# A change to a kernel

A Trainium2 kernel in Tile. Each change is traced through the code before it is run; then its result is given, and at the end why.

## The inputs

From the reference program:

~~~python
D_MODEL = 1024
BATCH = 1
SEQ = 1024
DEPTH = 1
CHUNK = 64
PLE_DIM = 256
HG_HEADS = 4
HG_DK = 128
HG_DV = (D_MODEL // 2) // HG_HEADS
HG_WIDTH = HG_HEADS * HG_DV
ML_HEADS = 4
ML_DV = (D_MODEL // 2) // ML_HEADS
ML_DQK = ML_DV // 2
ML_WIDTH = ML_HEADS * ML_DV
MIX_WIDTH = HG_WIDTH + ML_WIDTH
CONV_K = 4
D_FF = ((8 * D_MODEL + 3 * 256 - 1) // (3 * 256)) * 256
ALPHA = float((2 * DEPTH) ** 0.25)
BETA = float((8 * DEPTH) ** -0.25)
LN_EPS = 1e-5
RMS_EPS = 1e-6
ML_I_BIAS = -2.0
ML_F_BIAS_LO = 3.0
ML_F_BIAS_HI = 6.0
PROJ_SIZES = (
    HG_HEADS * HG_DK,
    HG_HEADS * HG_DK,
    HG_WIDTH,
    HG_WIDTH,
    ML_HEADS * ML_DQK,
    ML_HEADS * ML_DQK,
    ML_WIDTH,
    ML_WIDTH,
    ML_HEADS,
    ML_HEADS,
)
PROJ_WIDTH = sum(PROJ_SIZES)
kernel_name = "hymba_hgrn2_mlstm_deepnorm_block"
_first_inputs = setup_inputs
_narrow_inputs = setup_inputs
~~~

The reference program's inputs, by name, type and shape:

~~~text
x: float32 [1, 1024, 1024]
p: float32 [1, 1, 1024, 256]
w_in: float32 [1, 1024, 3592]
b_in: float32 [1, 3592]
hg_lb_logits: float32 [2, 512]
ml_conv_w: float32 [1, 4, 512]
ml_conv_b: float32 [1, 512]
hg_norm_g: float32 [1, 512]
ml_norm_g: float32 [1, 512]
w_out: float32 [1, 1024, 1024]
ln1_g: float32 [1, 1024]
ln1_b: float32 [1, 1024]
w_ffn_gate: float32 [1, 1024, 2816]
w_ffn_up: float32 [1, 1024, 2816]
w_ffn_down: float32 [1, 2816, 1024]
ln2_g: float32 [1, 1024]
ln2_b: float32 [1, 1024]
ple_w_proj: float32 [1, 256, 1024]
ple_w_gate: float32 [1, 1024, 1024]
ple_b_gate: float32 [1, 1024]
~~~

## The kernel

This version passes the check below.

~~~python
from contextlib import ExitStack
import numpy as np
import concourse.bass as bass
import concourse.tile as tile
from concourse import mybir
from concourse._compat import with_exitstack
F32 = mybir.dt.float32
F32R = mybir.dt.float32r
U8 = mybir.dt.uint8
AF = mybir.ActivationFunctionType
OP = mybir.AluOpType
AX = mybir.AxisListType
PSUM = bass.MemoryType.PSUM
DRAM = bass.MemoryType.DRAM
P = 128
S = 1024
D = 1024
NC = 8
KT = 8
DFF = 2816
NF = DFF // P
HB = 512
EARLY = 5
KORD = (4, 5, 6, 7, 0, 1, 2, 3)
LEVELS = (1, 2, 4, 8, 16, 32, 64)
ALPHA = 2.0 ** 0.25
LN_EPS = 1e-5
RMS_EPS = 1e-6
NEG = -1e30
class Ctx:
    pass
@with_exitstack
def block_kernel(ctx, tc, a, out):
    g = Ctx()
    g.tc, g.nc, g.a, g.out = tc, tc.nc, a, out
    nc = tc.nc
    g.act, g.dve, g.pool, g.pe, g.sp = nc.scalar, nc.vector, nc.gpsimd, nc.tensor, nc.sync
    consts = ctx.enter_context(tc.tile_pool(name="consts", bufs=1))
    dram = ctx.enter_context(tc.tile_pool(name="dram", bufs=1, space=DRAM))
    xt = ctx.enter_context(tc.tile_pool(name="xt", bufs=4))
    mp = ctx.enter_context(tc.tile_pool(name="mp", bufs=16))
    g.hv_d = dram.tile([NC, P, 512], F32, name="hv_d")
    g.mv_d = dram.tile([NC, P, 512], F32, name="mv_d")
    g.mq_d = dram.tile([NC, P, 4, P], F32, name="mq_d")
    g.x1_d = dram.tile([NC, P, D], F32, name="x1_d")
    g.pp_d = dram.tile([NC, P, D], F32, name="pp_d")
    g.h_d = dram.tile([NF, P, S], F32, name="h_d")
    def const(name, p_=consts):
        t = p_.tile(list(a[name].shape), F32, name="c_" + name, bufs=1)
        g.sp.dma_start(t, a[name])
        return t
    def big(name):
        return xt.tile([P, KT, HB], F32R, tag="big", bufs=4, name=name)
    def mtile(name):
        return mp.tile([P, HB], F32, tag="m", bufs=16, name=name)
    def split(hi, lo, raw):
        g.act.copy(hi, raw)
        g.dve.tensor_sub(lo, raw, hi.bitcast(F32))
    def mm3(acc, lhs, rhs, first, last):
        (lh, ll), (rh, rl) = lhs, rhs
        g.pe.matmul(acc, lh, rh, start=first, stop=False)
        g.pe.matmul(acc, lh, rl, start=False, stop=False)
        g.pe.matmul(acc, ll, rh, start=False, stop=last)
    def weights(pool_, width, nraw, nhl):
        def wtile(src, n=1024):
            raw = pool_.tile([P, width], F32, name="wraw", bufs=nraw)
            g.sp.dma_start(raw[:, :n], src)
            hl = pool_.tile([P, 2, width], F32R, name="whl", bufs=nhl)
            hi, lo = hl[:, 0], hl[:, 1]
            split(hi[:, :n], lo[:, :n], raw[:, :n])
            return hi, lo
        return wtile
    g.const, g.big, g.mtile, g.split, g.mm3, g.weights = const, big, mtile, split, mm3, weights
    g.m8 = consts.tile([P, 8], F32)
    g.dve.memset(g.m8, -0.5)
    def ln_rows(y, p_):
        st = p_.tile([P, 2, 6], F32, name="st6")
        for s in range(2):
            g.dve.bn_stats(st[:, s], y[:, s * HB:(s + 1) * HB])
        mv = p_.tile([P, 4], F32, name="mvs")
        g.dve.bn_aggr(mv[:, 0:2], st)
        ve, rs = mv[:, 2:3], mv[:, 3:4]
        g.dve.tensor_scalar(ve, mv[:, 1:2], LN_EPS, None, op0=OP.add)
        g.pool.tensor_tensor(rs, ve, g.m8[:, :1], op=OP.pow)
        g.dve.tensor_scalar(y, y, mv[:, 0:1], rs, op0=OP.subtract, op1=OP.mult)
    g.ln_rows = ln_rows
    g.mix = {}
    g.mp = mp
    with tc.tile_pool(reuse_waits="tile", name="wp", bufs=3) as wp:
        g.wp = wp
        g.wtile = weights(wp, 1056, 2, 3)
        with ExitStack() as es:
            mixers(g, es)
        ff = ExitStack()
        g.psC = ff.enter_context(tc.tile_pool(reuse_waits="tile", name="psC", bufs=8, space=PSUM))
        g.fw = ff.enter_context(tc.tile_pool(reuse_waits="tile", name="fw", bufs=4, side="right"))
        g.fh = ff.enter_context(tc.tile_pool(reuse_waits="tile", name="fh", bufs=7, side="right"))
        g.fs = ff.enter_context(tc.tile_pool(reuse_waits="tile", name="fs", bufs=6, side="right"))
        with ExitStack() as es:
            out_proj(g, es)
    with ff:
        with ExitStack() as es:
            ffn_up(g, es)
    with ExitStack() as es:
        ffn_down(g, es)
def mixers(g, es):
    a, act, dve, pool, pe, sp = g.a, g.act, g.dve, g.pool, g.pe, g.sp
    wtile, mm3, split, mtile = g.wtile, g.mm3, g.split, g.mtile
    kc = es.enter_context(g.tc.tile_pool(reuse_waits="tile", name="kc", bufs=1))
    mx = es.enter_context(g.tc.tile_pool(reuse_waits="tile", name="mx", bufs=2))
    ps = es.enter_context(g.tc.tile_pool(reuse_waits="tile", name="psA", bufs=1, space=PSUM))
    def bank(tag, shape, name):
        return ps.tile(shape, F32, tag=tag, bufs={"ft": 2, "hg": 3, "ml": 3}[tag], name=name)
    xh, xl = [], []
    for b in range(2):
        xh.append(g.big("xh"))
        xl.append(g.big("xl"))
    warm = mx.tile([P, HB], F32, name="st", bufs=2)
    dve.memset(warm, 0.0)
    wb = bank("hg", [P, 512], "warm")
    for _ in range(2):
        pe.matmul(wb, warm[:, :P], warm, start=True, stop=True)
    gts = kc.tile([P, NC, 8], F32)
    accs = [bank(("ml", "ft", "ft", "hg", "hg", "hg", "ml", "ml")[t], [P, 512], f"tok{t}") for t in range(NC)]
    def xs(t, k):
        tt = slice((t % 4) * P, (t % 4 + 1) * P)
        return xh[t // 4][:, k, tt], xl[t // 4][:, k, tt]
    def ws(hl, k, n):
        return tuple(w[:, (k % 4) * n:(k % 4 + 1) * n] for w in hl[k // 4])
    mvg, xraw = [], []
    for k in range(KT):
        kk, q = divmod(k, 4)
        if q == 0:
            wr = g.wp.tile([P, 1056], F32, name="wraw", bufs=2)
            hl = g.wp.tile([P, 2, 1056], F32R, name="whl", bufs=3)
            mvg.append((hl[:, 0], hl[:, 1], wr))
        cs = slice(q * 264, (q + 1) * 264)
        sp.dma_start(wr[:, cs], a["wt0"][:, kk, cs])
        for b in range(2):
            raw = mtile("xraw")
            sp.dma_start(raw, a["xT"][:, k, b * HB:(b + 1) * HB])
            xraw.append(raw)
    for k in range(KT):
        kk, q = divmod(k, 4)
        cs = slice(q * 264, (q + 1) * 264)
        hi, lo, wr = mvg[kk]
        (dve.tensor_copy if k == 0 else act.copy)(hi[:, cs], wr[:, cs])
        dve.tensor_sub(lo[:, cs], wr[:, cs], hi[:, cs].bitcast(F32))
        for b in range(2):
            raw = xraw[2 * k + b]
            (dve.tensor_copy if k == 0 else act.copy)(xh[b][:, k], raw)
            dve.tensor_sub(xl[b][:, k], raw, xh[b][:, k].bitcast(F32))
        for t in range(NC):
            mm3(accs[t][:, :264], xs(t, k), ws([m[:2] for m in mvg], k, 264), k == 0, k == KT - 1)
    btok = kc.tile([P, 520], F32)
    def load_btok(off, n):
        src = a["btok"]
        sp.dma_start(btok[:, :n], bass.AP(tensor=src.tensor, offset=src.offset + off, ap=[[0, P], [1, n]]))
    load_btok(0, 520)
    fbias = g.const("fbias", kc)
    convw = g.const("convw", kc)
    convb = g.const("convb", kc)
    g.ident = ident = g.const("ident")
    causal = g.const("causal", kc)
    eye4 = g.const("eye4", kc)
    lbl = g.const("lbl", kc)
    normg = g.const("normg", kc)
    g.ln1c = g.const("ln1c")
    def stage(nm):
        return mx.tile([P, HB], F32, name="st", bufs=2)
    def put_tok(c, acc, off, n, dst, new=stage):
        vs = new("vs")
        dve.tensor_add(vs[:, :256], acc[:, :256], btok[:, off:off + 256])
        act.dma_start(dst, vs[:, 0:256])
    conv0 = wtile(a["wf"][8])
    for t in range(NC):
        dve.tensor_add(gts[:, t], accs[t][:, 256:264], btok[:, 256:264])
    for t in range(NC):
        put_tok(t, accs[t], 0, 264, g.mv_d[t, :, 0:256], mtile)
    streams = []
    def pump():
        for st in list(streams):
            if next(st, "end") == "end":
                streams.remove(st)
    def finish(st, until="end"):
        while next(st, "end") not in ("end", until):
            pass
        if until == "end" and st in streams:
            streams.remove(st)
    def tok_group(nm, off, dst, d0):
        hl = [wtile(a[nm][:, kk], 1024) for kk in range(2)]
        for t0 in range(0, NC, 2):
            acc = bank("ft", [P, 2, 256], "ft")
            for t in range(2):
                for k in range(KT):
                    mm3(acc[:, t], xs(t0 + t, k), ws(hl, k, 256), k == 0, k == KT - 1)
                if t == 0:
                    pump()
            vs = mx.tile([P, 2, 256], F32, name="st", bufs=2)
            dve.tensor_add(vs, acc, btok[:, None, off:off + 256].to_broadcast([P, 2, 256]))
            act.dma_start(dst[t0:t0 + 2, :, d0:d0 + 256].rearrange("t p n -> p t n"), vs)
            pump()
    def f_tile(i, evac, w=None):
        hi, lo = (t[:, :1024].rearrange("p (k f) -> p k f", k=KT) for t in w or wtile(a["wf"][i]))
        for b in range(2):
            acc = bank("ft", [P, 512], "ft")
            for k in range(KT):
                mm3(acc, (hi[:, k], lo[:, k]), (xh[b][:, k], xl[b][:, k]), k == 0, k == KT - 1)
                if k == 3:
                    pump()
            evac(b, acc)
            pump()
    sm = {}
    for nm in ("ab", "en", "u1", "cr", "lf", "ig"):
        sm[nm] = kc.tile([P, NC, 4], F32, name="gp_" + nm)
    z = gts[:, :, 4:8]
    ab, en, u1, cr = sm["ab"], sm["en"], sm["u1"], sm["cr"]
    dve.scalar_tensor_tensor(ab, z, -1.0, z, op0=OP.mult, op1=OP.max)
    act.activation(en, ab, AF.Exp, scale=-1.0)
    dve.tensor_scalar(u1, en, 1.0, None, op0=OP.add)
    act.activation(ab, u1, AF.Ln)
    dve.scalar_tensor_tensor(cr, u1, -1.0, en, op0=OP.add, op1=OP.subtract)
    dve.reciprocal(u1, u1)
    dve.tensor_mul(cr, cr, u1)
    dve.tensor_sub(ab, ab, cr)
    dve.scalar_tensor_tensor(sm["lf"], z, 0.0, ab, op0=OP.min, op1=OP.subtract)
    dve.tensor_copy(sm["ig"], gts[:, :, 0:4])
    nfb = kc.tile([P, 4], F32)
    dve.tensor_scalar(nfb, fbias[:, 0:4], -1.0, None, op0=OP.mult)
    lb = kc.tile([P, 4], F32)
    omlb = kc.tile([P, 4], F32)
    le = kc.tile([P, 4, 2], F32)
    lm = kc.tile([P, 4], F32)
    dve.tensor_max(lm, lbl[:, :, 0], lbl[:, :, 1])
    for r in range(2):
        dve.tensor_sub(le[:, :, r], lbl[:, :, r], lm)
    act.activation(le, le, AF.Exp)
    dve.tensor_add(lm, le[:, :, 0], le[:, :, 1])
    dve.reciprocal(lm, lm)
    dve.tensor_mul(lb, le[:, :, 0], lm)
    dve.tensor_mul(omlb, le[:, :, 1], lm)
    up = kc.tile([P, 3 + HB], F32, tag="early", name="upad")
    for j in range(4):
        def conv_evac(b, acc):
            if b == 0:
                dve.memset(up[:, 0:3], 0.0)
            else:
                dve.tensor_copy(up[:, 0:3], up[:, HB:HB + 3])
            act.activation(up[:, 3:3 + HB], acc, AF.Identity, bias=fbias[:, 8 + j:9 + j], scale=1.0)
            r = stage("st")
            dve.tensor_scalar(r, up[:, 0:HB], convw[:, j, 0:1], convb[:, j:j + 1], op0=OP.mult, op1=OP.add)
            for k in range(1, 4):
                dve.scalar_tensor_tensor(r, up[:, k:k + HB], convw[:, j, k:k + 1], r,
                                         op0=OP.mult, op1=OP.add)
            act.activation(r, r, AF.Silu)
            act.dma_start(g.mq_d[4 * b:4 * b + 4, :, j].rearrange("c p t -> p c t"),
                          r.rearrange("p (c t) -> p c t", c=4))
        f_tile(8 + j, conv_evac, None if j else conv0)
    tok_group("wt1", 264, g.mv_d, 256)
    def staged(nm, n=512):
        t = g.wp.tile([P, 1056], F32, name="wraw", bufs=2)
        sp.dma_start(t[:, :n], a[nm].rearrange("p h t -> p (h t)"))
        return t[:, :n].rearrange("p (h t) -> p h t", t=P)
    sel = kc.tile([P, 2, P], F32R)
    selr = staged("sel")
    dve.tensor_copy(sel, selr[:, 0:2])
    lhsD = [kc.tile([P, P], F32R, name=f"lhsD{i}") for i in range(2)]
    wrow = [kc.tile([P, P], F32R, name=f"wrow{i}") for i in range(2)]
    for i in range(2):
        dve.tensor_copy(lhsD[i], selr[:, 2])
        dve.tensor_copy(wrow[i], selr[:, 3])
    ind = staged("ind")
    rhsD = [kc.tile([P, 4, P], F32R, tag="early", name="rhsD")] * 2
    dve.tensor_copy(rhsD[0], ind)
    rcol = [kc.tile([64, P], F32, name=f"rcol{i}") for i in range(2)]
    for i in range(2):
        dve.memset(rcol[i], 0.0)
    lvl = kc.tile([P, 7, 256], U8)
    for l0, l1 in ((0, 4), (4, 7)):
        n = (l1 - l0) * 256
        raw = g.wp.tile([P, 1056], F32, name="wraw", bufs=2)
        rv = raw[:, :n].rearrange("p (l t) -> p l t", t=256)
        sp.dma_start(rv, a["lvl"][:, l0:l1])
        dve.tensor_copy(lvl[:, l0:l1], rv)
    ones_row = kc.tile([4, P], F32)
    dve.memset(ones_row, 1.0)
    Cst = kc.tile([P, 2, 129], F32)
    dve.memset(Cst, 0.0)
    mst = [kc.tile([4, 1], F32, name=f"mst{i}") for i in range(2)]
    dve.memset(mst[0], 0.0)
    mixT = g.mix
    for k in (4, 5, 6, 7, 0, 1, 2, 3):
        for b in range(2):
            mixT[k, b] = mtile(f"mix{k}")
    def rms(tag, views, scale_r):
        sq = mx.tile([P, 4, P], F32, name="sq", bufs=1)
        for sl, v in views:
            act.activation(sq[:, sl], v, AF.Square)
        ss = mx.tile([P, 4], F32, name="ss" + tag)
        dve.tensor_reduce(ss, sq, axis=AX.X, op=OP.add)
        if scale_r is not None:
            dve.tensor_mul(ss, ss, scale_r)
            dve.tensor_mul(ss, ss, scale_r)
        dve.tensor_scalar(ss, ss, 1.0 / P, RMS_EPS, op0=OP.mult, op1=OP.add)
        rs = mx.tile([P, 4], F32, name="rs" + tag)
        pool.tensor_tensor(rs, ss, g.m8[:, :4], op=OP.pow)
        if scale_r is not None:
            dve.tensor_mul(rs, rs, scale_r)
        on = mx.tile([P, 4, P], F32, name="on" + tag, bufs=1)
        for sl, v in views:
            n = len(range(4)[sl])
            dve.tensor_mul(on[:, sl], v, rs[:, sl][:, :, None].to_broadcast([P, n, P]))
        return on
    def mlstm(c):
        i = c % 2
        qk = mx.tile([P, 4, P], F32, name="mqk")
        sp.dma_start(qk, g.mq_d[c])
        v = mx.tile([P, 4, 129], F32, name="mv")
        sp.dma_start(v[:, :, 0:P], g.mv_d[c].rearrange("p (h d) -> p h d", h=4))
        dve.memset(v[:, :, P:P + 1], 1.0)
        pg = bank("ml", [P, 2, P], "pg")
        pe.transpose(pg[0:4, 0], sm["ig"][:, c], ident)
        pe.transpose(pg[0:4, 1], sm["lf"][:, c], ident)
        mprev, mnew = mst[i], mst[1 - i]
        def row(nm, dt=F32, bufs=1):
            return mx.tile([4, P], dt, name=nm, bufs=bufs)
        gg = row("g")
        dve.tensor_tensor_scan(gg, ones_row, pg[0:4, 1], 0.0, op0=OP.mult, op1=OP.add)
        ar = row("ar")
        dve.tensor_sub(ar, pg[0:4, 0], gg)
        M = row("M")
        dve.tensor_tensor_scan(M, ar, ar, mprev, op0=OP.max, op1=OP.max)
        dve.tensor_add(mnew, gg[:, P - 1:P], M[:, P - 1:P])
        nme = mx.tile([4, 1], F32, name="nme")
        dve.tensor_scalar(nme, M[:, P - 1:P], -1.0, None, op0=OP.mult)
        mt = row("mt")
        dve.tensor_add(mt, gg, M)
        act.activation(rcol[i][32:36], mt, AF.Exp, scale=-1.0)
        act.activation(rcol[i][0:4], ar, AF.Exp, bias=nme, scale=1.0)
        wi = row("wi")
        act.activation(wi, M, AF.Exp, bias=mprev, scale=-1.0)
        mh = row("mh", F32R)
        dve.tensor_scalar(mh, M, -1.0, None, op0=OP.mult)
        ml = row("ml")
        dve.scalar_tensor_tensor(ml, M, -1.0, mh.bitcast(F32), op0=OP.mult, op1=OP.subtract)
        eb = eye4[0:4, :, None].to_broadcast([4, 4, P])
        dve.tensor_mul(rhsD[i][0:4], mh.bitcast(F32)[:, None, :].to_broadcast([4, 4, P]), eb)
        dve.tensor_mul(rhsD[i][32:36], ml[:, None, :].to_broadcast([4, 4, P]), eb)
        ah = row("ah", F32R)
        dve.tensor_copy(ah, ar)
        dve.tensor_copy(lhsD[i][64:68], ah.bitcast(F32))
        dve.tensor_sub(lhsD[i][96:100], ar, ah.bitcast(F32))
        wh = row("wh", F32R)
        dve.tensor_copy(wh, wi)
        dve.tensor_copy(wrow[i][0:4], wh.bitcast(F32))
        dve.tensor_sub(wrow[i][32:36], wi, wh.bitcast(F32))
        yield
        yield
        yield
        pc = bank("ml", [P, 64], "pc")
        pe.transpose(pc, rcol[i], ident[0:64, 0:64])
        cols = mx.tile([P, 64], F32, name="cols")
        act.copy(cols, pc)
        pw = bank("ml", [P, 2, P], "pw")
        for p in range(2):
            pe.matmul(pw[:, p], sel[:, p], wrow[i], start=True, stop=True)
        qw = mx.tile([P, 2, P], F32, name="qw", bufs=1)
        dve.scalar_tensor_tensor(qw, qk[:, 0:2], 0.125, pw, op0=OP.mult, op1=OP.mult)
        wold = mx.tile([P, 2], F32, name="wold")
        dve.tensor_copy(wold, pw[:, :, P - 1])
        pd = bank("ml", [P, 4, P], "pd")
        pe.matmul(pd, lhsD[i], rhsD[i], start=True, stop=True)
        E = mx.tile([P, 4, P], F32, name="E")
        dve.tensor_tensor(E, pd, causal[:, None, :].to_broadcast([P, 4, P]), op=OP.min)
        act.activation(E, E, AF.Exp)
        yield
        for q in range(2):
            pr = slice(64 * q, 64 * q + 64)
            pq = bank("ml", [P, 2, P], "pq")
            for p in range(2):
                pe.matmul(pq[:, p], qk[pr, 2 + p], qk[pr, p], start=True, stop=True)
            Eq = E[:, q::2]
            dve.scalar_tensor_tensor(Eq, pq, 0.125, Eq, op0=OP.mult, op1=OP.mult)
        pk = bank("ml", [P, 2, P], "pk")
        for p in range(2):
            pe.transpose(pk[:, p], qk[:, 2 + p], ident)
        kws = mx.tile([P, 4, 64], F32, name="kws", bufs=1)
        dve.tensor_mul(kws, pk.rearrange("p a (b d) -> p (a b) d", b=2),
                       cols[:, 0:4, None].to_broadcast([P, 4, 64]))
        yield
        views = []
        den = mx.tile([P, 4], F32, name="den")
        for q in range(2):
            pr = slice(64 * q, 64 * q + 64)
            pn = bank("ml", [P, 2, 129], "pn")
            for p in range(2):
                pe.matmul(pn[:, p], E[:, 2 * p + q], v[:, 2 * p + q], start=True, stop=c == 0)
                if c:
                    pe.matmul(pn[:, p], qw[pr, p], Cst[pr, p], start=False, stop=True)
            dn = den[:, q::2]
            dve.tensor_max(dn, pn[:, :, P], cols[:, 32 + q:36:2])
            dve.scalar_tensor_tensor(dn, pn[:, :, P], -1.0, dn, op0=OP.mult, op1=OP.max)
            views.append((slice(q, 4, 2), pn[:, :, 0:P]))
        dve.reciprocal(den, den)
        if c < NC - 1:
            pst = bank("ml", [P, 2, 129], "pst")
            for h in range(4):
                pe.matmul(pst[64 * (h % 2):64 * (h % 2) + 64, h // 2], kws[:, h], v[:, h], start=True, stop=True)
            for p in range(2):
                dve.scalar_tensor_tensor(Cst[:, p], Cst[:, p], wold[:, p:p + 1], pst[:, p], op0=OP.mult, op1=OP.add)
        on = rms("m", views, den)
        yield
        yield
        pt = bank("ml", [P, 4, P], "pt")
        for h in range(4):
            pe.transpose(pt[:, h], on[:, h], ident)
        tt = slice((c % 4) * P, (c % 4 + 1) * P)
        for h in range(4):
            act.copy(mixT[4 + h, c // 4][:, tt], pt[:, h])
    def chain(*gens):
        for gen in gens:
            yield from gen
    def together(*gens):
        live = [(x, None) for x in gens]
        while live:
            live = [(x, r) for x, r in ((x, next(x, "end")) for x, _ in live) if r != "end"]
            yield "tail" if all(r == "tail" for _, r in live) else None
    ml_stream = chain(*[mlstm(c) for c in range(NC)])
    streams.append(ml_stream)
    def hf_tile(h):
        r = []
        def evac(b, acc):
            f = mx.tile([P, HB], F32, name="f")
            k = mx.tile([P, HB], F32, name="k", bufs=3)
            act.activation(f, acc, AF.Sigmoid, bias=fbias[:, h:h + 1], scale=1.0)
            act.activation(k, acc, AF.Sigmoid, bias=nfb[:, h:h + 1], scale=-1.0)
            dve.tensor_scalar(f, f, omlb[:, h:h + 1], lb[:, h:h + 1], op0=OP.mult, op1=OP.add)
            dve.tensor_scalar(k, k, omlb[:, h:h + 1], None, op0=OP.mult)
            r.append((f, k))
        f_tile(h, evac)
        return r
    def hq_tile(h):
        r = []
        def evac(b, acc):
            q = mx.tile([P, 4, 192], F32, name="q", bufs=3)
            act.activation(q[:, :, 0:P], acc.rearrange("p (c t) -> p c t", c=4), AF.Silu,
                           bias=fbias[:, 4 + h:5 + h], scale=1.0)
            r.append(q)
        f_tile(4 + h, evac)
        return r
    state = {}
    def hgrn(h, b, q, k, f):
        v = mx.tile([P, 4, P], F32, name="hv")
        sp.dma_start(v, g.hv_d[4 * b:4 * b + 4, :, h * P:(h + 1) * P].rearrange("c p d -> p c d"))
        k, f = (t.rearrange("p (c t) -> p c t", c=4) for t in (k, f))
        qq = q
        q, q1 = qq[:, :, 0:P], qq[:, :, P:192]
        def even(t):
            return t.rearrange("p c (b two) -> p c b two", two=2)[:, :, :, 0]
        def odd(t):
            return t.rearrange("p c (b two) -> p c b two", two=2)[:, :, :, 1]
        A = mx.tile([P, 4, P], F32, name="A")
        dve.tensor_mul(q1, odd(q), odd(f))
        for c0 in (0, 2):
            cc = slice(c0, c0 + 2)
            pd = bank("hg", [P, 2, 192], "sc")
            for c in range(2):
                pe.matmul(pd[:, c], k[:, c0 + c], qq[:, c0 + c], start=True, stop=True)
            dve.tensor_mul(A[:, cc], pd[:, :, 0:P], ident[:, None, :].to_broadcast([P, 2, P]))
            dve.copy_predicated(odd(A[:, cc]), lvl[:, 0, 0:P].rearrange("p (c b) -> p c b", c=2), pd[:, :, P:192])
        dve.tensor_mul(even(q), even(q), even(f))
        tot = f.rearrange("p c t -> p (c t)")
        for li, L in enumerate(LEVELS):
            n = 2 * L
            if L >= 32:
                yield
                pd = bank("hg", [P, 4, P], "sc")
                for c in range(4):
                    for s in range(0, P, n):
                        pe.matmul(pd[s:s + L, c, 0:L], k[:, c, s:s + L], q[:, c, s + L:s + n], start=True, stop=True)
                for s in range(0, P, n):
                    act.copy(A[s:s + L, :, s + L:s + n], pd[s:s + L, :, 0:L])
            elif L > 1:
                yield
                pd = bank("hg", [P, 4, P], "sc")
                for c in range(4):
                    pe.matmul(pd[:, c], k[:, c], q[:, c], start=True, stop=True)
                vw = lambda t: t.rearrange("p h (b n) -> p (h b) n", n=n)[:, :, L:n]
                dve.copy_predicated(vw(A), lvl[:, li].rearrange("p (b l) -> p b l", l=L), vw(pd))
            nb = 256 // L
            tv = tot.rearrange("p (b two) -> p b two", two=2)
            t4 = tot.rearrange("p (c b two) -> p c b two", c=4, two=2)
            kv = k.rearrange("p h (b n) -> p (h b) n", n=n)[:, :, 0:L]
            if L == 1:
                dve.tensor_mul(odd(q), q1, t4[:, :, :, 0])
            else:
                qv = q.rearrange("p h (b n) -> p h b n", n=n)[:, :, :, L:n]
                dve.tensor_mul(qv, qv, t4[:, :, :, 0:1].to_broadcast([P, 4, nb // 4, L]))
            dve.tensor_mul(kv, kv, tv[:, :, 1:2].to_broadcast([P, nb, L]))
            nt = mx.tile([P, nb], F32, name=f"tot{L}", bufs=1 if L < 64 else 2)
            dve.tensor_mul(nt, tv[:, :, 0], tv[:, :, 1])
            tot = nt
        yield
        yield
        pk = bank("hg", [P, 4, P], "pkt")
        for c in range(4):
            pe.transpose(pk[:, c], k[:, c], ident)
        kt = mx.tile([P, 4, P], F32, name="kt", bufs=1)
        act.copy(kt, pk)
        yield
        pst = bank("hg", [P, 4, P], "hst")
        for c in range(4):
            pe.matmul(pst[:, c], kt[:, c], v[:, c], start=True, stop=True)
        Sn = mx.tile([P, 4, P], F32, name="Sn", bufs=2)
        first = state.get(h)
        state[h] = Sn[:, 3]
        for c in range(4):
            prev = Sn[:, c - 1] if c else first
            if prev is None:
                dve.tensor_copy(Sn[:, c], pst[:, c])
            else:
                dve.scalar_tensor_tensor(Sn[:, c], prev, tot[:, c:c + 1], pst[:, c], op0=OP.mult, op1=OP.add)
        yield
        po = bank("hg", [P, 4, P], "po")
        for c in range(4):
            prev = Sn[:, c - 1] if c else first
            pe.matmul(po[:, c], A[:, c], v[:, c], start=True, stop=prev is None)
            if prev is not None:
                pe.matmul(po[:, c], q[:, c], prev, start=False, stop=True)
        on = rms("h", [(slice(0, 4), po)], None)
        for _ in range(5):
            yield "tail"
        pt = bank("hg", [P, 4, P], "pt")
        for c in range(4):
            pe.transpose(pt[:, c], on[:, c], ident)
        act.copy(mixT[h, b], pt.rearrange("p c t -> p (c t)"))
    head_streams = {}
    def head(h):
        fk = hf_tile(h)
        qs = hq_tile(h)
        if h:
            finish(head_streams[h - 1], 'tail')
        head_streams[h] = together(*[hgrn(h, b, qs[b], fk[b][1], fk[b][0]) for b in range(2)])
        streams.append(head_streams[h])
    load_btok(520, 512)
    def ple_proj(s):
        pw = wtile(a["wpp"][s])
        for b in range(2):
            ph, pl = (t[:, :1024].rearrange("p (k t) -> p k t", k=2) for t in wtile(a["pT"][b]))
            for t in range(4):
                tt = slice(t * P, (t + 1) * P)
                pp = bank("ft", [P, 512], "pp")
                for k in range(2):
                    ks = slice(k * HB, (k + 1) * HB)
                    mm3(pp, (ph[:, k, tt], pl[:, k, tt]), tuple(w[:, ks] for w in pw), k == 0, k == 1)
                r = stage("ppo")
                act.copy(r, pp)
                act.dma_start(g.pp_d[4 * b + t, :, s * HB:(s + 1) * HB], r)
                if t % 2:
                    pump()
    tok_group("wt2", 0, g.hv_d, 0)
    head(0)
    tok_group("wt3", 256, g.hv_d, 256)
    head(1)
    ple_proj(0)
    head(2)
    ple_proj(1)
    head(3)
    for j in (4, 5, 6, 7, 0, 1, 2, 3):
        finish(ml_stream if j >= 4 else head_streams[j])
        def gate_evac(b, acc):
            r = stage("st")
            act.activation(r, acc, AF.Silu if j < 4 else AF.Sigmoid, bias=fbias[:, 12 + j:13 + j], scale=1.0)
            m = mixT[j, b]
            dve.scalar_tensor_tensor(m, m, normg[:, j:j + 1], r, op0=OP.mult, op1=OP.mult)
        f_tile(12 + j, gate_evac)
def out_proj(g, es):
    a, act, dve, pool, pe, sp = g.a, g.act, g.dve, g.pool, g.pe, g.sp
    wtile, mm3, split = g.wtile, g.mm3, g.split
    lnp = es.enter_context(g.tc.tile_pool(reuse_waits="tile", name="lnp", bufs=2))
    ps = g.psC
    g.x1T = {}
    def acc_bank(name):
        return ps.tile([P, 512], F32, tag="q", bufs=8, name=name)
    mixhl = []
    for b in range(2):
        mixhl.append((g.big("mixh"), g.big("mixl")))
        for k in KORD:
            split(mixhl[b][0][:, k], mixhl[b][1][:, k], g.mix[k, b])
    first_half = ffn_tools(g, acc_bank)[-1]
    def wo(b, s):
        mh, ml = mixhl[b]
        accs = [acc_bank(f"wo{t}") for t in range(4)]
        for i, k in enumerate(KORD):
            if i % 2 == 0:
                hi, lo = wtile(a["wo"][s, k // 2])
            ks = slice((k % 2) * HB, (k % 2 + 1) * HB)
            for t in range(4):
                tt = slice(t * P, (t + 1) * P)
                mm3(accs[t], (mh[:, k, tt], ml[:, k, tt]), (hi[:, ks], lo[:, ks]), i == 0, i == KT - 1)
        if (b, s) == (1, 1):
            g.early = [first_half(f) for f in range(2)]
        return accs
    def add_up(ys, s, accs):
        for t in range(4):
            hs = slice(s * HB, (s + 1) * HB)
            dve.scalar_tensor_tensor(ys[t][:, hs], ys[t][:, hs], ALPHA, accs[t], op0=OP.mult, op1=OP.add)
    def rows(b):
        ys = [lnp.tile([P, D], F32, name="y", bufs=4) for _ in range(4)]
        for t in range(4):
            act.dma_start(ys[t], a["x"][(4 * b + t) * P:(4 * b + t + 1) * P])
        return ys
    def transposed(b, ys):
        for k in range(KT):
            pt = ps.tile([P, 4, P], F32, tag="q", bufs=8, name="pt")
            for t in range(4):
                pe.transpose(pt[:, t], ys[t][:, k * P:(k + 1) * P], g.ident)
            g.x1T[k, b] = g.mtile(f"x1T{k}")
            act.activation(g.x1T[k, b], pt.rearrange("p c t -> p (c t)"), AF.Identity,
                           bias=g.ln1c[:, 1, k:k + 1], scale=g.ln1c[:, 0, k:k + 1])
        for t in range(4):
            act.dma_start(g.x1_d[4 * b + t], ys[t])
    y0 = rows(0)
    for s in range(2):
        add_up(y0, s, wo(0, s))
    for t in range(4):
        g.ln_rows(y0[t], lnp)
    accs = wo(1, 0)
    transposed(0, y0)
    y1 = rows(1)
    add_up(y1, 0, accs)
    g.XA = x_combo(g, g.big("XA"), [(0, 0)], dve, g.mtile)
    g.XB = x_combo(g, g.big("XB"), [(0, 0), ((4, 0), OP.add)], dve, g.mtile)
    add_up(y1, 1, wo(1, 1))
    for t in range(4):
        g.ln_rows(y1[t], lnp)
    transposed(1, y1)
    g.early += [first_half(f) for f in range(2, EARLY)]
def x_combo(g, t, terms, eng, tmp):
    for k in range(4):
        k0, b0 = terms[0]
        raw = g.x1T[k0 + k, b0]
        if len(terms) > 1:
            (k1, b1), op = terms[1]
            raw = tmp("xs")
            eng.tensor_tensor(raw, g.x1T[k0 + k, b0], g.x1T[k1 + k, b1], op=op)
        g.split(t[:, k], t[:, 4 + k], raw)
    return t
def ffn_tools(g, bank):
    act, dve, fw = g.act, g.dve, g.fw
    def summed(name):
        return fw.tile([P, HB], F32, tag="ws", bufs=3, name=name)
    def product(name, wa, wb, op, xc):
        raw = wa
        if wb is not None:
            raw = summed("wsum")
            dve.tensor_tensor(raw, wa, wb, op=op)
        hl = g.fh.tile([P, 2, 4, P], F32R, name="fhl", bufs=7)
        hi, lo = hl[:, 0], hl[:, 1]
        g.split(hi.rearrange("p k f -> p (k f)"), lo.rearrange("p k f -> p (k f)"), raw)
        acc = bank(name)
        for k in range(4):
            g.mm3(acc, (hi[:, k], lo[:, k]), (xc[:, k], xc[:, 4 + k]), k == 0, k == 3)
        return acc
    def keep(acc, name):
        t = g.fs.tile([P, HB], F32, tag="S", bufs=6, name=name)
        act.copy(t, acc)
        return t
    def load(nm, f):
        t = fw.tile([P, 1024], F32, tag="wraw", bufs=4, name=nm)
        g.sp.dma_start(t, g.a[nm][f])
        return t
    def first_half(f, U=None):
        U = load("wu", f) if U is None else U
        u0, u1 = U[:, 0:HB], U[:, HB:]
        s3 = keep(product("m3", u0, u1, OP.subtract, g.XA), "s3")
        m5 = product("m5", u1, None, None, g.XB)
        return s3, m5
    return summed, product, keep, load, first_half
def ffn_up(g, es):
    act, dve, pool = g.act, g.dve, g.pool
    cb = es.enter_context(g.tc.tile_pool(reuse_waits="tile", name="cb", bufs=3))
    ADD, SUB = OP.add, OP.subtract
    bank = lambda name: g.psC.tile([P, HB], F32, tag="q", bufs=8, name=name)
    summed, product, keep, load, first_half = ffn_tools(g, bank)
    def cbt(name):
        return cb.tile([P, KT, HB], F32R, tag="cb", bufs=3, name=name)
    def h_rows(f, b):
        if b == 0 and f < len(g.h0):
            return g.h0[f]
        hr = g.mtile("hr")
        g.sp.dma_start(hr, g.h_d[f, :, b * HB:(b + 1) * HB])
        return hr
    def rtile(name):
        return g.mp.tile([P, HB], F32R, tag="m", bufs=16, name=name)
    g.h0 = []
    g.h_rows = h_rows
    t = g.x1T
    made = {}
    def in_place(eng, dst, other, op):
        for k in range(4):
            d = t[dst[0] + k, dst[1]]
            eng.tensor_tensor(d, d, t[other[0] + k, other[1]], op=op)
    def xd():
        return x_combo(g, g.big("XD"), [(0, 1), ((4, 1), ADD)], dve, summed)
    def xc():
        return x_combo(g, g.big("XC"), [(4, 1)], dve, summed)
    def xf():
        in_place(dve, (0, 1), (0, 0), SUB)
        return x_combo(g, cbt("XF"), [(0, 1)], dve, summed)
    def xe():
        in_place(pool, (0, 0), (4, 1), ADD)
        return x_combo(g, cbt("XE"), [(0, 0)], dve, summed)
    def xg():
        return x_combo(g, cbt("XG"), [(4, 0)], dve, summed)
    in_place(pool, (4, 0), (4, 1), SUB)
    make = {"XD": xd, "XC": xc, "XE": xe, "XF": xf, "XG": xg}
    def X(name):
        if name not in made:
            made[name] = make[name]()
        return made[name]
    for f in range(NF):
        if f == NF - 1:
            g.h0 = [h_rows(j, 0) for j in range(3)]
        G = load("wg", f)
        g0, g1 = G[:, 0:HB], G[:, HB:]
        U = load("wu", f)
        u0, u1 = U[:, 0:HB], U[:, HB:]
        s3, m5 = g.early[f] if f < EARLY else first_half(f, U)
        c12 = g.mtile("c12")
        dve.tensor_add(c12, m5, s3)
        s2 = keep(product("m2", g0, None, None, X("XD")), "s2")
        d = g.mtile("d")
        pool.tensor_sub(d, s3, s2)
        m4 = product("m4", g1, g0, SUB, X("XC"))
        c21 = g.mtile("c21")
        dve.tensor_add(c21, m4, s2)
        sil1 = g.mtile("sil1")
        act.activation(sil1, c21, AF.Silu)
        if f == NF - 1:
            g.hl0 = [(rtile("hh"), rtile("hl")) for _ in range(2)]
            for (hi, lo), hr in zip(g.hl0, g.h0):
                g.split(hi, lo, hr)
        m6 = product("m6", g0, u0, ADD, X("XF"))
        s1 = keep(product("m1", g0, u1, ADD, X("XE")), "s1")
        pool.tensor_add(d, d, s1)
        w = g.mtile("w")
        pool.tensor_sub(w, c21, c12)
        dve.tensor_add(w, w, d)
        h1 = g.mtile("h1")
        dve.tensor_add(h1, m6, d)
        dve.tensor_mul(h1, h1, sil1)
        act.dma_start(g.h_d[f, :, HB:], h1)
        m7 = product("m7", g1, u1, ADD, X("XG"))
        sil0 = g.mtile("sil0")
        dve.tensor_add(sil0, m7, w)
        act.activation(sil0, sil0, AF.Silu)
        dve.tensor_mul(sil0, sil0, c12)
        act.dma_start(g.h_d[f, :, 0:HB], sil0)
def ffn_down(g, es):
    a, act, dve, pool, pe, sp = g.a, g.act, g.dve, g.pool, g.pe, g.sp
    mm3, split = g.mm3, g.split
    yp = es.enter_context(g.tc.tile_pool(reuse_waits="tile", name="yp", bufs=1))
    xb = es.enter_context(g.tc.tile_pool(reuse_waits="tile", name="xb", bufs=2))
    wd = es.enter_context(g.tc.tile_pool(reuse_waits="tile", name="wd", bufs=2, side="right"))
    fp = es.enter_context(g.tc.tile_pool(reuse_waits="tile", name="fp", bufs=3, side="right"))
    ps = es.enter_context(g.tc.tile_pool(reuse_waits="tile", name="psD", bufs=1, space=PSUM))
    def big2(name):
        return xb.tile([P, KT, HB], F32R, tag="big2", bufs=2, name=name)
    def wtile(src, new=g.big):
        raw = wd.tile([P, 2, 1024], F32, name="wraw", bufs=2)
        sp.dma_start(raw, src)
        hl = new("whl").rearrange("p a b -> p (a b)").rearrange("p (q x n) -> p q x n", q=2, x=2)
        for q in range(2):
            split(hl[:, q, 0], hl[:, q, 1], raw[:, q])
        return hl
    def acc_bank(name):
        return ps.tile([P, 512], F32, tag="q", bufs=8, name=name)
    def row(nm):
        t = yp.tile([P, D], F32, tag="row", bufs=4, name=nm)
        sp.dma_start(t, bass.AP(tensor=a[nm].tensor, offset=a[nm].offset, ap=[[0, P], [1, D]]))
        return t
    rw = {}
    def residual(b):
        if b == 0:
            for n in ("ln1g", "ln1b", "ln2g", "ln2b"):
                rw[n] = row(n)
            for n in ("ln1g", "ln1b"):
                dve.tensor_scalar(rw[n], rw[n], ALPHA, None, op0=OP.mult)
        ys = [yp.tile([P, D], F32, name="y", bufs=8) for _ in range(4)]
        for t in range(4):
            act.dma_start(ys[t], g.x1_d[4 * b + t])
            dve.tensor_mul(ys[t], ys[t], rw["ln1g"])
            dve.tensor_add(ys[t], ys[t], rw["ln1b"])
        return ys
    def down(b, hook):
        accs = [[acc_bank(f"dn{t}{s}") for s in range(2)] for t in range(4)]
        for f in range(NF):
            if f % 2 == 0:
                w = wtile(a["wd"][f // 2])
            hr = g.h_rows(f, b)
            if b == 0 and f < len(g.hl0):
                hl = g.hl0[f]
            else:
                t2 = fp.tile([P, 2, HB], F32R, name="hhl", bufs=3)
                hl = (t2[:, 0], t2[:, 1])
                split(*hl, hr)
            if f in hook:
                hook[f]()
            for t in range(4):
                tt = slice(t * P, (t + 1) * P)
                for s in range(2):
                    ss = slice(s * HB, (s + 1) * HB)
                    mm3(accs[t][s], (hl[0][:, tt], hl[1][:, tt]), (w[:, f % 2, 0, ss], w[:, f % 2, 1, ss]),
                        f == 0, f == NF - 1)
        return accs
    def add_up(ys, accs, t, s):
        ss = slice(s * HB, (s + 1) * HB)
        dve.tensor_add(ys[t][:, ss], ys[t][:, ss], accs[t][s])
    def norm(ys):
        for t in range(4):
            g.ln_rows(ys[t], yp)
            dve.tensor_mul(ys[t], ys[t], rw["ln2g"])
            dve.tensor_add(ys[t], ys[t], rw["ln2b"])
    def transposed(ys, x2, k):
        pt = ps.tile([P, 4, P], F32, tag="q", bufs=8, name="pt")
        for t in range(4):
            pe.transpose(pt[:, t], ys[t][:, k * P:(k + 1) * P], g.ident)
        split(x2[0][:, k], x2[1][:, k], pt.rearrange("p c t -> p (c t)"))
    def gate_mm(acc, x2, t, k, w, cs=slice(0, HB)):
        tt = slice(t * P, (t + 1) * P)
        n = slice((k % 2) * HB + cs.start, (k % 2) * HB + cs.stop)
        q = (k // 2) % 2
        mm3(acc, (x2[0][:, k, tt], x2[1][:, k, tt]), (w[:, q, 0, n], w[:, q, 1, n]), k == 0, k == KT - 1)
    def emit(b, s, t, ys, acc, cs=slice(0, HB)):
        ss = slice(s * HB + cs.start, s * HB + cs.stop)
        n = cs.stop - cs.start
        pp = g.mtile("pp")[:, :n]
        sp.dma_start(pp, g.pp_d[4 * b + t, :, ss])
        zg = g.mtile("zg")[:, :n]
        dve.tensor_add(zg, acc, rw["pleb"][:, ss])
        act.activation(zg, zg, AF.Sigmoid)
        dve.tensor_mul(zg, zg, pp)
        dve.tensor_add(zg, zg, ys[t][:, ss])
        act.dma_start(g.out[(4 * b + t) * P:(4 * b + t + 1) * P, ss], zg)
    def ple(b, s, ys, x2, hook):
        accs = [acc_bank(f"pg{t}") for t in range(4)]
        for k in range(KT):
            if k % 4 == 0:
                w = wtile(a["wpg"][s, k // 4])
            if k in hook:
                hook[k]()
            for t in range(4):
                gate_mm(accs[t], x2, t, k, w)
        for t in range(4):
            emit(b, s, t, ys, accs[t])
    def ple_by_token(b, s, ys, x2):
        w = [wtile(a["wpg"][s, kk], big2) for kk in range(2)]
        for t, c0, c1 in ((0, 0, HB), (1, 0, HB), (2, 0, HB), (3, 0, HB // 2), (3, HB // 2, HB)):
            acc = acc_bank(f"pg{t}")[:, :c1 - c0]
            for k in range(KT):
                gate_mm(acc, x2, t, k, w[k // 4], slice(c0, c1))
            emit(b, s, t, ys, acc, slice(c0, c1))
    y = {}
    accs = down(0, {6: lambda: y.update({0: residual(0)})})
    for t in range(4):
        for s in range(2):
            add_up(y[0], accs, t, s)
    accs = down(1, {2: lambda: norm(y[0]), 8: lambda: y.update({1: residual(1)})})
    rw["pleb"] = row("pleb")
    x20 = [big2("x2h"), big2("x2l")]
    for t in range(4):
        for s in range(2):
            add_up(y[1], accs, t, s)
            transposed(y[0], x20, 2 * t + s)
    ple(0, 0, y[0], x20, {4: lambda: norm(y[1])})
    x21 = [g.big("x2h"), g.big("x2l")]
    ple(0, 1, y[0], x20, {6: lambda: [transposed(y[1], x21, k) for k in range(KT)]})
    ple(1, 0, y[1], x21, {})
    ple_by_token(1, 1, y[1], x21)
def _layout(inputs):
    i = {k: np.asarray(v) for k, v in inputs.items()}
    c = np.ascontiguousarray
    w = i["w_in"][0]
    bi = i["b_in"][0]
    HQ, HF, HV, HG, MQ, MK, MV, MO, GT = 0, 512, 1024, 1536, 2048, 2304, 2560, 3072, 3584
    cols = [HF + 128 * h for h in range(4)] + [HQ + 128 * h for h in range(4)]
    cols += [MQ, MQ + 128, MK, MK + 128]
    cols += [HG + 128 * h for h in range(4)] + [MO + 128 * h for h in range(4)]
    def ftile(m, c0):
        return m[:, c0:c0 + P].reshape(-1, P, P).transpose(1, 0, 2).reshape(P, -1)
    def tokw(m):
        n = m.shape[1]
        return c(m.reshape(2, 4, P, n).transpose(2, 0, 1, 3).reshape(P, 2, 4 * n))
    def halves(m):
        kk = m.shape[0] // 256
        return c(m.reshape(kk, 2, P, 2, HB).transpose(3, 0, 2, 1, 4).reshape(2, kk, P, 2 * HB))
    toks = [np.concatenate([w[:, MV:MV + 256], w[:, GT:GT + 8]], 1)]
    toks += [w[:, o:o + 256] for o in (MV + 256, HV, HV + 256)]
    r = {}
    r["x"] = i["x"][0]
    r["xT"] = c(i["x"][0].T.reshape(KT, P, S).transpose(1, 0, 2))
    r["pT"] = c(i["p"][0, 0].T.reshape(2, P, 2, HB).transpose(2, 1, 0, 3).reshape(2, P, 2 * HB))
    r["wf"] = c(np.stack([ftile(w, k) for k in cols]))
    for n, t in enumerate(toks):
        r[f"wt{n}"] = tokw(t)
    r["btok"] = c(np.concatenate([bi[MV:MV + 256], bi[GT:GT + 8], bi[MV + 256:MV + 512], bi[HV:HV + 512]]))
    r["fbias"] = c(np.stack([bi[k:k + P] for k in cols], 1))
    r["lbl"] = c(i["hg_lb_logits"].reshape(2, 4, P).transpose(2, 1, 0))
    r["convw"] = c(i["ml_conv_w"][0].reshape(4, 4, P).transpose(2, 1, 0))
    r["convb"] = c(i["ml_conv_b"][0].reshape(4, P).T)
    r["normg"] = c(np.concatenate([i["hg_norm_g"][0].reshape(4, P), i["ml_norm_g"][0].reshape(4, P)]).T)
    r["ln1c"] = c(np.stack([i["ln1_g"][0].reshape(KT, P).T, i["ln1_b"][0].reshape(KT, P).T], 1))
    r["wo"] = halves(i["w_out"][0])
    r["wg"] = c(np.stack([ftile(i["w_ffn_gate"][0], f * P) for f in range(NF)]))
    r["wu"] = c(np.stack([ftile(i["w_ffn_up"][0], f * P) for f in range(NF)]))
    r["wd"] = c(i["w_ffn_down"][0].reshape(NF // 2, 2, P, D).transpose(0, 2, 1, 3))
    r["wpp"] = halves(i["ple_w_proj"][0])[:, 0]
    r["wpg"] = c(halves(i["ple_w_gate"][0]).reshape(2, 2, 2, P, D).transpose(0, 1, 3, 2, 4))
    for nm, k in (("ln1g", "ln1_g"), ("ln1b", "ln1_b"), ("ln2g", "ln2_g"), ("ln2b", "ln2_b"), ("pleb", "ple_b_gate")):
        r[nm] = c(i[k][0])
    return r
def _shape_constants():
    r = {}
    r["ident"] = np.eye(P, dtype=np.float32)
    s = np.arange(P)
    lvl = np.zeros((P, 7, 4, 64), np.float32)
    for li, L in enumerate(LEVELS):
        tsec = s[(s // L) % 2 == 1]
        m = (s[:, None] // (2 * L) == tsec[None] // (2 * L)) & ((s[:, None] // L) % 2 == 0)
        lvl[:, li] = m[:, None, :]
    r["lvl"] = lvl.reshape(P, 7, 256)
    r["causal"] = np.where(s[:, None] <= s[None], 0.0, NEG).astype(np.float32)
    eye4 = np.zeros((P, 4), np.float32)
    eye4[:4] = np.eye(4)
    r["eye4"] = eye4
    sel = np.zeros((P, 4, P), np.float32)
    for p in range(2):
        for q in range(2):
            for base in (0, 32):
                sel[base + 2 * p + q, p, 64 * q:64 * q + 64] = 1.0
    sel[0:4, 2] = 1.0
    sel[32:36, 2] = 1.0
    r["sel"] = sel
    ind = np.zeros((P, 4, P), np.float32)
    for h in range(4):
        ind[64 + h, h] = 1.0
        ind[96 + h, h] = 1.0
    r["ind"] = ind
    return r
def kernel(**inputs):
    import concourse.bacc as bacc
    from concourse.bass_utils import run_bass_kernel_spmd as run
    nc = bacc.Bacc("TRN2", target_bir_lowering=False, num_devices=1)
    arrays = {**_layout(inputs), **_shape_constants()}
    args = {}
    feed = {}
    for name, v in arrays.items():
        v = np.ascontiguousarray(v)
        feed["in_" + name] = v
        args[name] = nc.dram_tensor("in_" + name, v.shape, mybir.dt.from_np(v.dtype), kind="ExternalInput").ap()
    out = nc.dram_tensor("out_0", (S, D), F32, kind="ExternalOutput").ap()
    with tile.TileContext(nc) as tc:
        block_kernel(tc, args, out)
    r = run(nc, [feed], core_ids=[0])
    return r.results[0]["out_0"].reshape(1, S, D)
~~~

## The check

Each version is built for the chip and then run in the instruction-level simulator with its race detector on. The run must end, and the outputs must be finite and agree with the reference within bounds. A version can fail by a data race, a semaphore race, a deadlock, NaN or inf, wrong values, a read of memory that it has not written, or a refusal by the build. The simulator fills memory that was never written with NaN and refuses most reads of bytes that still belong to an earlier tile. Tile gives a tile its slot at its first write; tiles of one tag take their slots in the order in which the code first writes them, while other ready work may be reordered; a deadlock over slots is found when the kernel is built.

## Change 1, to the kernel above

~~~diff
--- before.py
+++ after.py
@@ -20,9 +20,13 @@
 DFF = 2816
 NF = DFF // P
 HB = 512
+VW = P + 2
+BK = 32
+NB = P // BK
 EARLY = 5
 KORD = (4, 5, 6, 7, 0, 1, 2, 3)
 LEVELS = (1, 2, 4, 8, 16, 32, 64)
+NLV = 5
 ALPHA = 2.0 ** 0.25
 LN_EPS = 1e-5
 RMS_EPS = 1e-6
@@ -275,16 +279,18 @@
     rcol = [kc.tile([64, P], F32, name=f"rcol{i}") for i in range(2)]
     for i in range(2):
         dve.memset(rcol[i], 0.0)
-    lvl = kc.tile([P, 7, 256], U8)
-    for l0, l1 in ((0, 4), (4, 7)):
-        n = (l1 - l0) * 256
-        raw = g.wp.tile([P, 1056], F32, name="wraw", bufs=2)
-        rv = raw[:, :n].rearrange("p (l t) -> p l t", t=256)
-        sp.dma_start(rv, a["lvl"][:, l0:l1])
-        dve.tensor_copy(lvl[:, l0:l1], rv)
+    lvl = kc.tile([P, NLV, 64], U8)
+    lvr = g.wp.tile([P, 1056], F32, name="wraw", bufs=2)
+    lvv = lvr[:, :NLV * 64].rearrange("p (l t) -> p l t", t=64)
+    sp.dma_start(lvv, a["lvl"])
+    dve.tensor_copy(lvl, lvv)
+    eye = g.const("eye32", kc)
+    Ab = [kc.tile([P, 4, P], F32, name=f"A{i}") for i in range(2)]
+    for t in Ab:
+        pool.memset(t, 0.0)
     ones_row = kc.tile([4, P], F32)
     dve.memset(ones_row, 1.0)
-    Cst = kc.tile([P, 2, 129], F32)
+    Cst = kc.tile([P, 2, VW], F32)
     dve.memset(Cst, 0.0)
     mst = [kc.tile([4, 1], F32, name=f"mst{i}") for i in range(2)]
     dve.memset(mst[0], 0.0)
@@ -315,9 +321,9 @@
         i = c % 2
         qk = mx.tile([P, 4, P], F32, name="mqk")
         sp.dma_start(qk, g.mq_d[c])
-        v = mx.tile([P, 4, 129], F32, name="mv")
+        v = mx.tile([P, 4, VW], F32, name="mv")
         sp.dma_start(v[:, :, 0:P], g.mv_d[c].rearrange("p (h d) -> p h d", h=4))
-        dve.memset(v[:, :, P:P + 1], 1.0)
+        dve.memset(v[:, :, P:VW], 1.0)
         pg = bank("ml", [P, 2, P], "pg")
         pe.transpose(pg[0:4, 0], sm["ig"][:, c], ident)
         pe.transpose(pg[0:4, 1], sm["lf"][:, c], ident)
@@ -392,7 +398,7 @@
         den = mx.tile([P, 4], F32, name="den")
         for q in range(2):
             pr = slice(64 * q, 64 * q + 64)
-            pn = bank("ml", [P, 2, 129], "pn")
+            pn = bank("ml", [P, 2, VW], "pn")
             for p in range(2):
                 pe.matmul(pn[:, p], E[:, 2 * p + q], v[:, 2 * p + q], start=True, stop=c == 0)
                 if c:
@@ -403,7 +409,7 @@
             views.append((slice(q, 4, 2), pn[:, :, 0:P]))
         dve.reciprocal(den, den)
         if c < NC - 1:
-            pst = bank("ml", [P, 2, 129], "pst")
+            pst = bank("ml", [P, 2, VW], "pst")
             for h in range(4):
                 pe.matmul(pst[64 * (h % 2):64 * (h % 2) + 64, h // 2], kws[:, h], v[:, h], start=True, stop=True)
             for p in range(2):
@@ -459,15 +465,19 @@
             return t.rearrange("p c (b two) -> p c b two", two=2)[:, :, :, 0]
         def odd(t):
             return t.rearrange("p c (b two) -> p c b two", two=2)[:, :, :, 1]
-        A = mx.tile([P, 4, P], F32, name="A")
+        A = Ab[b]
+        D = mx.tile([P, 4, BK], F32, name="D")
         dve.tensor_mul(q1, odd(q), odd(f))
-        for c0 in (0, 2):
-            cc = slice(c0, c0 + 2)
-            pd = bank("hg", [P, 2, 192], "sc")
-            for c in range(2):
-                pe.matmul(pd[:, c], k[:, c0 + c], qq[:, c0 + c], start=True, stop=True)
-            dve.tensor_mul(A[:, cc], pd[:, :, 0:P], ident[:, None, :].to_broadcast([P, 2, P]))
-            dve.copy_predicated(odd(A[:, cc]), lvl[:, 0, 0:P].rearrange("p (c b) -> p c b", c=2), pd[:, :, P:192])
+        def blocks(dst, rhs, n):
+            for c in range(4):
+                for j in range(NB):
+                    s = slice(j * BK, (j + 1) * BK)
+                    pe.matmul(dst[s, c], k[:, c, s], rhs[:, c, j * n:(j + 1) * n], start=True, stop=True)
+        pd = bank("hg", [P, 4, BK + BK // 2], "sc")
+        blocks(pd[:, :, 0:BK], q, BK)
+        blocks(pd[:, :, BK:], q1, BK // 2)
+        dve.tensor_mul(D, pd[:, :, 0:BK], eye[:, None, :].to_broadcast([P, 4, BK]))
+        dve.copy_predicated(odd(D), lvl[:, 0].rearrange("p (c b) -> p c b", c=4), pd[:, :, BK:])
         dve.tensor_mul(even(q), even(q), even(f))
         tot = f.rearrange("p c t -> p (c t)")
         for li, L in enumerate(LEVELS):
@@ -482,11 +492,14 @@
                     act.copy(A[s:s + L, :, s + L:s + n], pd[s:s + L, :, 0:L])
             elif L > 1:
                 yield
-                pd = bank("hg", [P, 4, P], "sc")
-                for c in range(4):
-                    pe.matmul(pd[:, c], k[:, c], q[:, c], start=True, stop=True)
+                pd = bank("hg", [P, 4, BK], "sc")
+                blocks(pd, q, BK)
                 vw = lambda t: t.rearrange("p h (b n) -> p (h b) n", n=n)[:, :, L:n]
-                dve.copy_predicated(vw(A), lvl[:, li].rearrange("p (b l) -> p b l", l=L), vw(pd))
+                dve.copy_predicated(vw(D), lvl[:, li].rearrange("p (b l) -> p b l", l=L), vw(pd))
+                if n == BK:
+                    for j in range(NB):
+                        s = slice(j * BK, (j + 1) * BK)
+                        act.copy(A[s, :, s], D[s])
             nb = 256 // L
             tv = tot.rearrange("p (b two) -> p b two", two=2)
             t4 = tot.rearrange("p (c b two) -> p c b two", c=4, two=2)
@@ -924,12 +937,14 @@
     r = {}
     r["ident"] = np.eye(P, dtype=np.float32)
     s = np.arange(P)
-    lvl = np.zeros((P, 7, 4, 64), np.float32)
-    for li, L in enumerate(LEVELS):
-        tsec = s[(s // L) % 2 == 1]
-        m = (s[:, None] // (2 * L) == tsec[None] // (2 * L)) & ((s[:, None] // L) % 2 == 0)
+    sb = s % BK
+    lvl = np.zeros((P, NLV, 4, BK // 2), np.float32)
+    for li, L in enumerate(LEVELS[:NLV]):
+        tsec = s[:BK][(s[:BK] // L) % 2 == 1]
+        m = (sb[:, None] // (2 * L) == tsec[None] // (2 * L)) & ((sb[:, None] // L) % 2 == 0)
         lvl[:, li] = m[:, None, :]
-    r["lvl"] = lvl.reshape(P, 7, 256)
+    r["lvl"] = lvl.reshape(P, NLV, 64)
+    r["eye32"] = (sb[:, None] == s[None, :BK]).astype(np.float32)
     r["causal"] = np.where(s[:, None] <= s[None], 0.0, NEG).astype(np.float32)
     eye4 = np.zeros((P, 4), np.float32)
     eye4[:4] = np.eye(4)
~~~

### Trace

1. The diff, hunk by hunk.
- Constants: `VW = 130`, `BK = 32`, `NB = 4`, `NLV = 5`.
- `lvl` shrinks to `[P, 5, 64]` U8, staged through one `wraw` slot instead of two. New in pool `kc`: `c_eye32` and `A0`, `A1` of `[P, 4, P]`, zeroed by `pool.memset`. `Cst` widens to 130.
- `mv` widens to 130, with two columns of ones.
- `pn` and `pst`, tag `ml`, widen to `[P, 2, 130]`.
- `hgrn`: `A` becomes `Ab[b]`, new tile `D` of `[P, 4, 32]` in `mx`, new `blocks` with 16 matmuls on PSUM partitions `32j:32j+32`, first `pd` of `[P, 4, 48]`, tag `hg`.
- Levels 2 to 16 work on `D`, and at `n == BK` four copies move `D` into `A`.
- Host: `lvl` rebuilt per 32-block, `eye32` added.

2. Widening. `pn` and `pst` take 2 × 130 × 4 = 1040 bytes, inside one 2 KiB bank. `v[:, :, 0:P]` comes from the DMA and `v[:, :, P:VW]` from the memset, so all 130 columns are written. `den` still reads `pn[:, :, P]` and `views` reads `0:P`. Column 129 of `Cst` is a copy of column 128 that only reaches `pn` column 129, which nothing reads.

3. Are the operands of `blocks` legal? The stationary operand `k[:, c, s]` is 128 partitions by 32 columns, the output `dst[s, c]` starts at partition 0, 32, 64, 96 for j = 0 to 3. The Trainium skill, "TensorE: Matmul & The Clock Gate", states that the column tile comes from the output's start partition, at 0/32/64/96, and reports a measured 4×4 packing of 32-wide tiles. The same page warns that quadrant 3 of the `xbus_sel` table is unsupported, yet says that field left the matmul on trn2. Partition 96 is new for a matmul output in this kernel, whose earlier starts were 0 and 64. The stated rule admits it, and a small doubt of refusal remains.

4. Bank conflicts and written-bits in `blocks`. All 16 matmuls use the same row tile, all 128 rows. The Trainium skill, "PSUM — Partial Sum Buffer", states that different column tiles may share a bank and that a first matmul clears bits, not data. Each matmul has `start=True, stop=True`, so nothing accumulates. The second call writes columns 32:48 of each c and leaves columns 0:32 intact. The tile is 4 × 48 × 4 = 768 bytes and is wholly written before VectorE reads it.

5. Level 1 by hand. `q1` is 64 wide, entry m belongs to token 2m+1. Block j takes `q1[16j:16j+16]`, tokens 32j+1 to 32j+31, odd only, matching `odd(D)`, shape `[P, 4, 16]`. `eye32[p, t]` is 1 at `t == p % 32`, so `D` starts as the diagonal and is fully written by `dve.tensor_mul(D, ...)` before any predicated copy. For L = 1, `tsec` is 1, 3, ..., 31, and row p = 34 (`sb` = 2) is set where `tsec // 2 == 1`, token 3 of its block, as required. The mask view is `[P, 4, 16]`. The data `pd[:, :, BK:]` steps 48 per c, as the old one stepped 192. Mask and `D` are in SBUF, one input is in PSUM.

6. Levels 2 to 16. For L = 2, n = 4: `vw(D)` is `[P, 32, 2]`, and the mask `64 / 2` gives `[P, 32, 2]`. The `tsec` order 2, 3, 6, 7, ... matches columns `L:n` of each group. For L = 16, n = 32: `vw(D)` is `[P, 4, 16]`, `tsec` is 16 to 31, the mask holds where `sb < 16`. Each `tsec` has 16 entries, so `BK // 2` fits. The merge `(h b)` is contiguous since `D` and `pd` have rows of exactly 32. Levels 32 and 64 never read `lvl`, so `li` stops at 4.

7. Is every byte of `A` right at `po`? The copies `act.copy(A[s, :, s], D[s])` fill four diagonal blocks, input and output on the same 32 partitions. L = 32 writes rows 0:32, columns 32:64, and rows 64:96, columns 96:128. L = 64 writes rows 0:64, columns 64:128. That is 4 + 2 + 4 = 10 blocks, the whole upper triangle. The six lower blocks keep the zeros of `pool.memset(t, 0.0)`, traced before the first `head`, and no line overwrites them.

8. Is `Ab[b]` shared across heads safely? `head(h)` calls `finish(head_streams[h - 1], 'tail')` before it creates the new streams. `together` reports "tail" only when every live generator has yielded it, which lies after the `po` matmuls, the last readers of `A`. Both b streams advance in step, and the tail lasts five yields. Could head 0 be past its tail window? Then its `po` is traced already, and `finish` runs on to "end". For h = 1, 2, 3 the writes therefore follow the earlier reads in the trace, and Tile orders that write after read on the persistent tile. The two b streams use separate tiles.

9. Slots. `D` has the pool's 2 buffers. The first step writes `D` for b = 0, then b = 1. Both are last read at L = 16, well before the tail, so the next head finds both slots releasable. On tag `hg`, 3 banks, the first step takes one bank per stream instead of two, each read before the next yield. The `wraw` sequence loses one tile, and `lvr` is freed by its own `dve.tensor_copy`. No cycle arises from these.

10. Names. The local `D` shadows the global only inside `hgrn`, which has no other use of it. `eye32` reaches `args` through the loop over `arrays`. `lvr[:, :320]` matches `a["lvl"]`, `[P, 5, 64]`.

11. Space per partition. Removed: `A` in `mx`, 2 × 2048 = 4096, and `lvl` 1792 − 320 = 1472. Added: `Ab` 4096, `D` 2 × 512 = 1024, `eye` 128, `mv` 2 × 16, `Cst` 8. The net is about 280 bytes less, though 2752 bytes move into `kc`.

12. Engine neighbours. The two memsets on GpSimd write separate SBUF tiles, and their later accessors sit on ScalarE and TensorE under Tile's waits. The new VectorE instructions have all SBUF inputs starting at partition 0. The removed `cc` loop carried no explicit wait.

13. Weighing. No fault was followed to a failure. The values equal the old construction block by block. The riskiest new accesses are the matmul output at partition 96, covered by the tile-position rule of step 3, and the reuse of `Ab[b]`, closed by `finish(head_streams[h - 1], 'tail')`. The forecast is a pass, with a build refusal as the remaining possibility.

Verdict before the run: it passes the check (chance of passing: 77 in 100).

### Result

The version passed the check. It also gave the right result on a Trainium2 chip.

## Why change 1 passed

A near version read memory that it had not written, or went out of bounds:

~~~text
RuntimeError: Attempt to read data for psum tensor sc_1675 (id: 54) accessed memory that's potentially conflicting with
  - tok3_99 (line 115, id: 5)
~~~

From that version to this one (the hunks that bear on the fault; 3 others are left out):

~~~diff
--- before.py
+++ after.py
@@ -464,19 +466,17 @@
         def odd(t):
             return t.rearrange("p c (b two) -> p c b two", two=2)[:, :, :, 1]
-        A = mx.tile([P, 4, P], F32, name="A")
-        pool.memset(A, 0.0)
+        A = Ab[b]
+        D = mx.tile([P, 4, BK], F32, name="D")
         dve.tensor_mul(q1, odd(q), odd(f))
         def blocks(dst, rhs, n):
             for c in range(4):
-                for j in range(P // BK):
+                for j in range(NB):
                     s = slice(j * BK, (j + 1) * BK)
-                    r = slice(j * n, (j + 1) * n)
-                    pe.matmul(dst[s, c, r], k[:, c, s], rhs[:, c, r], start=True, stop=True)
-        pd = bank("hg", [P, 4, P], "sc")
-        blocks(pd, q, BK)
-        p1 = bank("hg", [P, 4, 64], "sc1")
-        blocks(p1, q1, BK // 2)
-        dve.copy_predicated(A, eye8[:, None, :].to_broadcast([P, 4, P]), pd)
-        dve.copy_predicated(odd(A), lvl[:, 0].rearrange("p (c b) -> p c b", c=4), p1)
+                    pe.matmul(dst[s, c], k[:, c, s], rhs[:, c, j * n:(j + 1) * n], start=True, stop=True)
+        pd = bank("hg", [P, 4, BK + BK // 2], "sc")
+        blocks(pd[:, :, 0:BK], q, BK)
+        blocks(pd[:, :, BK:], q1, BK // 2)
+        dve.tensor_mul(D, pd[:, :, 0:BK], eye[:, None, :].to_broadcast([P, 4, BK]))
+        dve.copy_predicated(odd(D), lvl[:, 0].rearrange("p (c b) -> p c b", c=4), pd[:, :, BK:])
         dve.tensor_mul(even(q), even(q), even(f))
         tot = f.rearrange("p c t -> p (c t)")
@@ -493,8 +493,12 @@
             elif L > 1:
                 yield
-                pd = bank("hg", [P, 4, P], "sc")
+                pd = bank("hg", [P, 4, BK], "sc")
                 blocks(pd, q, BK)
                 vw = lambda t: t.rearrange("p h (b n) -> p (h b) n", n=n)[:, :, L:n]
-                dve.copy_predicated(vw(A), lvl[:, li].rearrange("p (b l) -> p b l", l=L), vw(pd))
+                dve.copy_predicated(vw(D), lvl[:, li].rearrange("p (b l) -> p b l", l=L), vw(pd))
+                if n == BK:
+                    for j in range(NB):
+                        s = slice(j * BK, (j + 1) * BK)
+                        act.copy(A[s, :, s], D[s])
             nb = 256 // L
             tv = tot.rearrange("p (b two) -> p b two", two=2)
~~~

The easiest place to break was the VectorE read of the `sc` bank after `blocks`. Each matmul there writes 32 partitions only, so the read must cover no byte that the matmuls skip. The deciding rule is the check's and the message's: most reads of bytes still belonging to an earlier tile are refused.

Here `bank("hg", [P, 4, BK + BK // 2], "sc")` is 48 wide, and `dst[s, c]` places every block j in the same columns on its own partitions. The two calls fill columns 0:32 and 32:48 on all 128 partitions. The later `[P, 4, BK]` tiles are filled likewise.

The near version wrote `dst[s, c, r]` into `[P, 4, P]`: 4 of 16 blocks per c. Among the others were bytes that still belonged to `tok3`, an earlier `hg` tile, which matches `sc_1675` against `tok3_99`. The reader was likely `dve.copy_predicated(A, eye8..., pd)`, which names the whole tile; the message does not give the instruction. Up to L = 16 the kernel before the change also read `sc` on every partition, but its matmuls there took whole 128-column chunks of `k` and wrote every partition.

On a chip the mask likely discards those stale bytes (not run).

The trace in hindsight. Step 4 decided it: the 768-byte tile is wholly written before VectorE reads it. Step 6 checked the `[P, 4, BK]` tiles for shape only and did not state that they are fully written.

Step 3's "earlier starts were 0 and 64" stands: no matmul or transpose of the old kernel writes from another start partition. Step 8 stands: `head(0)`'s stream, once exhausted, gives "end" at the first `next`, and otherwise `finish` stops at the next "tail"; either way `po` is traced. Step 11 slips in "2752 bytes": by its own figures `kc` grows by 2760, since the 8 bytes of `Cst` are there too; the net of 280 is right by those figures.

The build, the simulator pass and the chip run settle the doubt of step 3 about outputs at partition 96, and the pool fit that step 11 left untotalled.

To carry over. When full-width matmuls are replaced by 32-partition block matmuls, count the partitions and columns that the blocks write against the whole access pattern of the next PSUM reader, including a predicated copy whose mask would discard the rest.
